# A change to a kernel

A Trainium2 kernel in Tile. Each change is traced through the code before it is run; then its result is given, and at the end why.

## The inputs

From the reference program:

~~~python
D_MODEL = 1024
BATCH = 1
SEQ = 1024
DEPTH = 1
DEC_BATCH = 8
DEC_SEQ = 8
PAST_LEN = 8192
PAGE_SIZE = 128
SSD_EXPAND = 2
SSD_WIDTH = SSD_EXPAND * D_MODEL
SSD_HEAD_DIM = 64
SSD_HEADS = SSD_WIDTH // SSD_HEAD_DIM
SSD_GROUPS = 8
SSD_HEADS_PER_GROUP = SSD_HEADS // SSD_GROUPS
SSD_STATE = 128
SSD_CONV = 4
SSD_CHUNK = 128
SSD_CONV_DIM = SSD_WIDTH + 2 * SSD_GROUPS * SSD_STATE
S5_WIDTH = D_MODEL
S5_GROUP_SIZE = 16
S5_GROUPS = S5_WIDTH // S5_GROUP_SIZE
S5_STATE = 64
DT_MIN = 0.001
DT_MAX = 0.1
NORM_EPS = 1e-6
PROJ_SIZES = (SSD_WIDTH, SSD_CONV_DIM, SSD_HEADS, S5_WIDTH, S5_WIDTH, D_MODEL, D_MODEL)
PROJ_DIM = sum(PROJ_SIZES)
kernel_name = 'hybrid_ssd_s5_gated_decode_step'
_first_inputs = setup_inputs
_narrow_inputs = setup_inputs
~~~

The reference program's inputs, by name, type and shape:

~~~text
x_prompt: float32 [1, 1024, 1024]
x_sample: float32 [8, 8, 1024]
state_conv: float32 [1, 8, 3, 4096]
state_ssm: float32 [1, 8, 32, 64, 128]
state_s5_re: float32 [1, 8, 64, 64]
state_s5_im: float32 [1, 8, 64, 64]
norm_w: float32 [1, 1024]
w_in: float32 [1, 1024, 10272]
conv_w: float32 [1, 4, 4096]
conv_b: float32 [1, 4096]
dt_bias: float32 [1, 32]
A_log: float32 [1, 32]
D_ssd: float32 [1, 32]
ssd_norm_w: float32 [1, 2048]
w_down_ssd: float32 [1, 2048, 1024]
lam_re: float32 [1, 64, 64]
lam_im: float32 [1, 64, 64]
log_dt: float32 [1, 64]
B_re: float32 [1, 64, 64, 16]
B_im: float32 [1, 64, 64, 16]
C_re: float32 [1, 64, 16, 64]
C_im: float32 [1, 64, 16, 64]
D_s5: float32 [1, 1024]
w_glu: float32 [1, 1024, 1024]
b_glu: float32 [1, 1024]
w_down_s5: float32 [1, 1024, 1024]
w_out: float32 [1, 1024, 1024]
final_norm_w: float32 [1024]
~~~

## The kernel

This version passes the check below. Parts that the changes do not touch are left out, as marked.

~~~python
import math
from contextlib import ExitStack
from itertools import chain
import numpy as np
import concourse.bacc as bacc
import concourse.bass as bass
import concourse.tile as tile
from concourse import mybir
from concourse.bass_utils import run_bass_kernel_spmd
F32 = mybir.dt.float32
F32R = mybir.dt.float32r
I32 = mybir.dt.int32
AF = mybir.ActivationFunctionType
ALU = mybir.AluOpType
MUL, ADD, SUB, MAX, MIN = ALU.mult, ALU.add, ALU.subtract, ALU.max, ALU.min
P = 128
TOK = 1088
BLOCKS = ((0, 512), (512, 288), (800, 288))
HALF, QTR = 544, 272
RAW, SQ = 4, 5
EARLY = 5
RATE_S5, RATE_SSD = 1.55, 1.65
WARM = 8
EPS = 1e-6
NOSYNC = mybir.DependencyInfo(mybir.DependencyClass.NoSync, mybir.DependencyReason.DATA)
NEG = -1e30
STORES = {3: ((0, 2), (2, 4), (4, 6), (6, 8)), 5: ((0, 1), (5, 6), (1, 3), (6, 7), (3, 5), (7, 8))}
W_GLU, W_DS5, W_DSSD, W_OUT = 80, 88, 96, 112
C_ID, C_TRI, C_NEG, C_STRI, C_SNEG, C_SBLK, C_SB8, C_EYE, C_ONE, C_R4, C_S3 = 0, 128, 256, 384, 448, 512, 576, 584, 600, 728, 732
NCONST = 736
K_NW, K_CW, K_CB, K_SNW, K_BG, K_DS, K_D5, K_DTB, K_AL, K_FW = 0, 8, 136, 168, 184, 192, 208, 216, 248, 280
NPACK = 288
class Ordered:
    def __init__(self, tc, engine):
        self.tc, self.engine, self.last, self.filler = tc, engine, None, None
    def __getattr__(self, name):
        f = getattr(self.engine, name)
        def call(*args, **kw):
            ins = f(*args, **kw).ins
            if self.last is not None:
                self.tc.add_manual_dep(ins, self.last.name, NOSYNC, reason="order")
            self.last = ins
            if self.filler:
                filler, self.filler = self.filler, None
                next(filler, None)
                self.filler = filler
        return call
class Kernel:
    def __init__(self, ctx, tc, a):
        self.ctx, self.tc, self.a, self.nc = ctx, tc, a, tc.nc
        self.n = 0
        self.pe = Ordered(tc, tc.nc.tensor)
        self.sync0 = Ordered(tc, tc.nc.sync)
        self.side = []
        self.credit = 0.0
        self.sums = None
    def pool(self, name, side=None, **kw):
        p = self.tc.tile_pool(name=name, bufs=1, side=side, reuse_waits="tile", **kw)
        return p
    def name(self, s):
        self.n += 1
        return f"{s}_{self.n}"
    def t(self, pool, shape, tag, bufs=1, dt=F32):
        return pool.tile(shape, dt, tag=tag, bufs=bufs, name=self.name(tag))
    def mm(self, *args, **kw):
        self.pe.matmul(*args, **kw)
    def tr(self, *args):
        self.pe.transpose(*args)
    def psum(self, tag):
        bufs = {"d": 3, "t": 2, "y": 2, "s": 1}[tag]
        return self.pp.tile([P, 512], F32, tag=tag, bufs=bufs, name=self.name("ps" + tag))
    def rsqrt_steps(self, pool, v, shape, tag, V):
        y = self.t(pool, shape, tag + "y")
        w = self.t(pool, shape, tag + "w")
        V.tensor_scalar(y.bitcast(I32), v.bitcast(I32), 1, None, op0=ALU.logical_shift_right)
        yield y
        V.tensor_scalar(y.bitcast(I32), y.bitcast(I32), -1, 0x5F3759DF, op0=MUL, op1=ADD)
        yield y
        V.tensor_scalar(v, v, -0.5, None, op0=MUL)
        yield y
        for _ in range(3):
            V.tensor_tensor(w, v, y, op=MUL)
            yield y
            V.tensor_tensor(w, w, y, op=MUL)
            yield y
            V.scalar_tensor_tensor(y, w, 1.5, y, op0=ADD, op1=MUL)
            yield y
    def rsqrt(self, pool, v, shape, tag, V=None):
        for y in self.rsqrt_steps(pool, v, shape, tag, V or self.nc.vector):
            pass
        return y
    def weights(self, idx, sync=None, S=None, V=None, width=P):
        nc = self.nc
        raw = self.t(self.wp, [P, 8, width], "raw", 2)
        hi = self.t(self.wp, [P, 8, width], "whi", 2, F32R)
        lo = self.t(self.wp, [P, 8, width], "wlo", 2, F32R)
        (sync or nc.sync).dma_start(raw, self.a["wt"][idx] if idx is not None else self.a["wdt"])
        if S is None:
            self.split((hi, lo, raw), nc.scalar, nc.vector)
        return hi, lo, raw
    @staticmethod
    def split(w, S, V):
        hi, lo, raw = w
        S.copy(hi, raw)
        V.tensor_tensor(lo, raw, hi.bitcast(F32), op=SUB)
    def dense(self, idx, xh, xl, evac, width=P, blocks=BLOCKS, w=None, mid=None):
        wh, wl, _ = w or self.weights(idx, width=width)
        n = 8
        for bi, (b0, nb) in enumerate(blocks):
            ps = self.psum("d")
            for k in range(n):
                if mid and k == 4:
                    mid()
                for j, (l, m) in enumerate(((wh, xh), (wl, xh), (wh, xl))):
                    self.mm(ps[:width, :nb], l[:, k % 8], m[k][:, b0:b0 + nb],
                            start=k == 0 and j == 0, stop=k == n - 1 and j == 2)
            evac(bi, b0, nb, ps[:width, :nb])
            yield nb * len(blocks) / TOK if len(blocks) > 1 else 1
    def drive(self, main, rate=0.0):
        for part in main:
            self.credit += rate * (part or 1)
            while self.credit >= 1:
                self.credit -= 1
                self.stage()
    def stage(self):
        while self.side:
            try:
                next(self.side[0])
                return True
            except StopIteration:
                self.side.pop(0)
        return False
    def flush(self):
        while self.stage():
            pass
        self.credit = 0.0
    def cmul_steps(self, E, tmp, shape, ore, oim, ar, ai, br, bi, tag="cm"):
        for o, x, y, op in ((ore, br, bi, SUB), (oim, bi, br, ADD)):
            t1 = self.t(tmp, shape, tag + "1")
            t2 = self.t(tmp, shape, tag + "2")
            E.tensor_tensor(t1, ar, x, op=MUL)
            yield
            E.tensor_tensor(t2, ai, y, op=MUL)
            yield
            E.tensor_tensor(o, t1, t2, op=op)
            yield
    def cmul(self, *args, **kw):
        for _ in self.cmul_steps(*args, **kw):
            pass
    def setup(self):
# ... lines 151 to 155 left out
        self.dp = ctx.enter_context(self.tc.tile_pool(name="dram", bufs=1, space=bass.MemoryType.DRAM))
        self.cn = self.t(self.cp, [P, NCONST], "cn")
        self.pk = self.t(self.cp, [P, NPACK], "pk")
        cn = self.cn
        self.ident = cn[:, C_ID:C_ID + P]
        self.tri = cn[:, C_TRI:C_TRI + P]
        self.neg = cn[:, C_NEG:C_NEG + P]
        self.ones = cn[:, C_ONE:C_ONE + P]
        self.d = {}
        for nm, sh in (("cs", [32, TOK]), ("yz", [16, P, TOK]), ("ssq", [8, TOK]), ("rs", [8, TOK]),
                       ("sz5", [8, P, TOK]), ("ta", [8, P, TOK]), ("tb", [8, P, TOK]), ("mb", [8, P, TOK])):
            self.d[nm] = [self.dp.tile(sh[1:], F32, tag=f"{nm}{i}", name=f"d_{nm}{i}") for i in range(sh[0])] \
                if len(sh) == 3 else self.dp.tile(sh, F32, tag=nm, name=f"d_{nm}")
    def zt(self):
        return self.t(self.sg, [P, 512], "zt", 3)
    def norm_in(self, tiles, dst, V, params):
        nc, a, pk = self.nc, self.a, self.pk
        S, G = Ordered(self.tc, nc.scalar), Ordered(self.tc, nc.gpsimd)
        sync = self.sync0
        self.hh = [self.t(self.hp, [P, TOK], f"hh{k}", dt=F32R) for k in range(8)]
        self.hl = [self.t(self.hp, [P, TOK], f"hl{k}", dt=F32R) for k in range(8)]
        ws, bank, raw = {}, {}, {}
        W = HALF // 4
        nw = lambda k: pk[:, K_NW + k:K_NW + k + 1]
        sl = lambda h: slice(HALF * h, HALF * h + HALF)
        part = lambda h, b: slice(HALF * h + QTR * b, HALF * h + QTR * b + QTR)
        def weight(j, cuts=(0, 8)):
            ws[j] = [self.t(self.wp, [P, 8, P], tag, 2, dt) for tag, dt in (("whi", F32R), ("wlo", F32R), ("raw", F32))]
            for k in zip(cuts, cuts[1:]):
                sync.dma_start(ws[j][2][:, slice(*k)], a["wt"][tiles[j]][:, slice(*k)])
                yield
        def weight_split(j, k0, k1):
            wh, wl, wr = (x[:, k0:k1] for x in ws[j])
            S.copy(wh, wr)
            V.tensor_tensor(wl, wr, wh.bitcast(F32), op=SUB)
        def product(j, h, k):
            wh, wl, _ = ws[j]
            for b in range(2):
                if k == 0:
                    bank[j, h, b] = self.psum("tdyddtyd"[4 * h + 2 * (j % 2) + b])
                for i, (l, m) in enumerate(((wh, self.hh), (wl, self.hh), (wh, self.hl))):
                    self.mm(bank[j, h, b][:, :QTR], l[:, k], m[k][:, part(h, b)], start=k + i == 0, stop=k == 7 and i == 2)
        def pair(j, h, lag):
            for k in range(8 + lag):
# ... lines 200 to 203 left out
                for jj, kk in ((j, k), (j + 1, k - lag)):
                    if kk == 7:
                        for b in range(2):
                            ps = bank[jj, h, b][:, :QTR]
                            if jj < RAW:
                                raw[jj, h, b] = self.t(p0, [P, QTR], "z", 8)
                                S.copy(raw[jj, h, b], ps)
                            else:
                                self.silu_evac(dst[jj], HALF * h + QTR * b, ps)
                yield
        def some(g, n):
            for _ in range(n):
                next(g, None)
        with ExitStack() as st:
# ... lines 218 to 223 left out
            for _ in range(WARM):
                self.mm(acc[0][:, :P], wu, wu, start=True, stop=True)
            xr, sq, half = {}, {}, {}
            rsb = self.t(p0, [P, TOK], "rsb")
            def load(h, k):
                xr[h, k] = self.t(p0, [P, HALF], "x", 16)
                sync.dma_start(xr[h, k], a["xt"][:, k, sl(h)])
            def split_hi(k, h):
                S.activation(self.hh[k][:, sl(h)], xr[h, k], AF.Copy, scale=nw(k))
            def split_lo(k, h):
                V.scalar_tensor_tensor(self.hl[k][:, sl(h)], xr[h, k], nw(k), self.hh[k][:, sl(h)].bitcast(F32), op0=MUL, op1=SUB)
            def square(k, h, E):
                t = sq[h, k] = self.t(p0, [P, HALF], "sq", SQ)
                if E is S:
                    S.activation(t, xr[h, k], AF.Square)
                else:
                    E.tensor_tensor(t, xr[h, k], xr[h, k], op=MUL)
            def add(k, h):
                if k == 0 and h:
                    acc[h] = self.psum("s")
                for j in range(4):
                    self.mm(acc[h][32 * j:32 * j + 32, :W], on, sq[h, k][:, W * j:W * j + W], start=k == 0, stop=k == 7)
            def norms(h):
                v = self.t(p0, [P, W], "v")
                V.tensor_scalar(v, acc[h][:, :W], 1.0 / 1024, EPS, op0=MUL, op1=ADD)
                rs = self.rsqrt(p0, v, [P, W], "r", V)
                half[h] = self.t(p0, [P, 4, W], "sq", SQ)
                V.tensor_tensor(half[h], rs.unsqueeze(1).to_broadcast([P, 4, W]),
                                self.cn[:, C_R4:C_R4 + 4].unsqueeze(2).to_broadcast([P, 4, W]), op=MUL)
            def spread(h, b):
                ps = self.psum("s")
                self.mm(ps[:, :QTR], self.ones, half[h][:, 2 * b:2 * b + 2].rearrange("p j w -> p (j w)"), start=True, stop=True)
                S.copy(rsb[:, part(h, b)], ps[:, :QTR])
            def gates(h, js):
                todo = []
                for j in js:
                    for b in range(2):
                        z, th = raw[j, h, b], self.zt()[:, :QTR]
                        G.tensor_tensor(z, z, rsb[:, part(h, b)], op=MUL)
                        S.activation(th, z, AF.Tanh, scale=0.5)
                        todo.append((z, th, dst[j][:, part(h, b)]))
                        if len(todo) > 1:
                            gate(*todo.pop(0))
                        yield
                gate(*todo.pop())
            def gate(z, th, out):
                V.scalar_tensor_tensor(z, th, 1.0, z, op0=ADD, op1=MUL)
                sync.dma_start(out, z)
            def finish(h):
                def scale(k):
                    (G if h and k % 2 else V).tensor_tensor(xr[h, k], xr[h, k], rsb[:, sl(h)], op=MUL)
                scale(0)
                scale(1)
                for k in range(8):
                    if k < 6:
                        scale(k + 2)
                    split_hi(k, h)
                    split_lo(k, h)
                    yield
            w0 = weight(0, (0, 2, 8))
            sync.dma_start(pk[:, :8], a["pk"][:, :8])
            next(w0)
            load(0, 0)
# ... lines 287 to 289 left out
            for k in range(2, 8):
                load(0, k)
            sync.dma_start(self.cn, a["cn"])
            sync.dma_start(pk[:, 8:], a["pk"][:, 8:])
            for k in range(8):
                load(1, k)
# ... lines 296 to 305 left out
            for k in range(8):
                square(k, 0, S if k in (3, 5, 7) else G)
            for k in range(8):
                split_hi(k, 1)
# ... lines 310 to 312 left out
            A = pair(0, 0, 2)
# ... lines 314 to 323 left out
            A = pair(0, 1, 2)
            for k in range(10):
# ... lines 326 to 331 left out
                if k == 7:
                    for kk in range(4, 8):
                        square(kk, 1, S if kk % 2 else G)
                    weight_split(2, 0, 2)
                    weight_split(2, 2, 8)
# ... lines 337 to 340 left out
            A = pair(2, 0, 4)
# ... lines 342 to 351 left out
            A = pair(2, 1, 4)
# ... lines 353 to 367 left out
        V.filler = None
# ... lines 369 to 371 left out
    def decays(self, p):
        nc, pk, cn = self.nc, self.pk, self.cn
        V, S = nc.vector, nc.scalar
        W = 288
        keep = lambda nm, w=W: self.t(p, [P, w], nm)
        self.dt, self.ncs, self.dec = keep("dt"), keep("ncs"), keep("dec")
        self.etot, self.etots = keep("etot", 256), keep("etots", 256)
        if True:
            dts = self.t(p, [32, 1115], "xc", 8)
            b1, b2 = (self.t(p, [P, TOK], "ysb", 2) for _ in range(2))
# ... lines 382 to 385 left out
            for c in range(9):
                n = P if c < 8 else 64
                self.tr(ps[:n, c * 32:(c + 1) * 32], dts[:, c * P:c * P + n], self.ident[:32, :32])
            dt = self.dt
            bc = lambda c0: pk[:, c0:c0 + 32].unsqueeze(1).to_broadcast([P, 9, 32])
            v3 = lambda x: x.rearrange("p (c h) -> p c h", h=32)
            v, e, s = (b1[:, W * j:W * j + W] for j in range(3))
            s2, q, da = (b2[:, W * j:W * j + W] for j in range(3))
            nc.gpsimd.memset(v[64:, 256:], 0.0)
            V.tensor_tensor(v3(v)[:, :8], v3(ps[:, :W])[:, :8], bc(K_DTB)[:, :8], op=ADD)
            V.tensor_tensor(v[:64, 256:], ps[:64, 256:W], pk[:64, K_DTB:K_DTB + 32], op=ADD)
            V.scalar_tensor_tensor(e, v, -1.0, v, op0=MUL, op1=MAX)
            S.activation(e, e, AF.Exp, scale=-1.0)
# ... lines 399 to 408 left out
            ea = self.t(p, [P, 256], "xdt", 2)[:, :32]
            S.activation(ea, pk[:, K_AL:K_AL + 32], AF.Exp)
            V.scalar_tensor_tensor(v3(da), v3(dt), -1.0, ea.unsqueeze(1).to_broadcast([P, 9, 32]), op0=MUL, op1=MUL)
            dab = self.t(p, [64, 8, 32], "xdt", 2)
            V.tensor_tensor(dab, cn[:64, C_SB8:C_SB8 + 8].unsqueeze(2).to_broadcast([64, 8, 32]),
                            da[:64, 256:].unsqueeze(1).to_broadcast([64, 8, 32]), op=MUL)
            for _ in range(7):
                yield
            row = self.t(p, [32, 1115], "xc", 8)[:, :TOK]
            for c0 in (0, 4):
                ps = self.psum("y")
                for c in range(4):
                    cc = c0 + c
                    self.mm(ps[:32, c * P:(c + 1) * P], da[:, cc * 32:(cc + 1) * 32], self.tri, start=True, stop=True)
                V.tensor_copy(row[:, c0 * P:c0 * P + 512], ps[:32])
            ps = self.psum("s")
            self.mm(ps[:32, :64], da[:64, 256:], cn[:64, C_STRI:C_STRI + 64], start=True, stop=True)
            V.tensor_copy(row[:, 1024:], ps[:32, :64])
            nc.sync.dma_start(self.d["cs"], row)
            yield
            cs = self.psum("t")
            self.mm(cs[:, :256], self.tri, da[:, :256], start=True, stop=True)
            V.tensor_scalar(self.ncs[:, :256], cs[:, :256], -1.0, None, op0=MUL)
            css = self.psum("t")
            self.mm(css[:64, :32], cn[:64, C_STRI:C_STRI + 64], da[:64, 256:], start=True, stop=True)
            V.tensor_scalar(self.ncs[:64, 256:], css[:64, :32], -1.0, None, op0=MUL)
            tot = self.psum("y")
            self.mm(tot[:, :256], self.ones, da[:, :256], start=True, stop=True)
            S.activation(self.etot, tot[:, :256], AF.Exp)
            V.tensor_tensor(self.dec[:, :256], tot[:, :256], self.ncs[:, :256], op=ADD)
            tots = self.psum("y")
            self.mm(tots[:64, :32], cn[:64, C_SBLK:C_SBLK + 64], da[:64, 256:], start=True, stop=True)
            V.tensor_tensor(self.dec[:64, 256:], tots[:64, :32], self.ncs[:64, 256:], op=ADD)
            S.activation(self.dec[:, :256], self.dec[:, :256], AF.Exp)
            S.activation(self.dec[:64, 256:], self.dec[:64, 256:], AF.Exp)
            ts = self.psum("s")
            self.mm(ts[:, :256], self.ones[:64], dab.rearrange("p b h -> p (b h)"), start=True, stop=True)
            S.activation(self.etots, ts[:, :256], AF.Exp)
            yield
    def conv_tile(self, p, idx, mt, out):
        nc = self.nc
        V, S, G = nc.vector, nc.scalar, nc.gpsimd
# ... lines 451 to 454 left out
        def evac(bi, b0, nb, ps):
            if bi < 2:
                S.copy(xp[:, 3 + b0:3 + b0 + nb], ps)
            else:
# ... lines 459 to 464 left out
                W = 1112
# ... lines 466 to 472 left out
    def gate_tile(self, p, idx, out):
        nc = self.nc
        sz = self.t(p, [P, TOK], "sz", 3)
        out.append(sz)
        def evac(bi, b0, nb, ps):
            th = self.zt()
            nc.scalar.activation(th[:, :nb], ps, AF.Tanh, scale=0.5)
            nc.vector.scalar_tensor_tensor(sz[:, b0:b0 + nb], th[:, :nb], 1.0, ps, op0=ADD, op1=MUL)
        yield from self.dense(idx, self.hh, self.hl, evac)
    def silu_evac(self, dst, b0, ps, sync=None):
        nc, nb = self.nc, ps.shape[1]
        th = self.zt()
        nc.scalar.activation(th[:, :nb], ps, AF.Tanh, scale=0.5)
        nc.vector.scalar_tensor_tensor(th[:, :nb], th[:, :nb], 1.0, ps, op0=ADD, op1=MUL)
        (sync or nc.sync).dma_start(dst[:, b0:b0 + nb], th[:, :nb])
    def silu_out(self, idx, dst):
        yield from self.dense(idx, self.hh, self.hl, lambda bi, b0, nb, ps: self.silu_evac(dst, b0, ps))
    def tanh_out(self, idx, dst):
        nc = self.nc
        def evac(bi, b0, nb, ps):
            th = self.zt()
            nc.scalar.activation(th[:, :nb], ps, AF.Tanh, scale=0.5)
            nc.sync.dma_start(dst[:, b0:b0 + nb], th[:, :nb])
        yield from self.dense(idx, self.hh, self.hl, evac)
    def ssd(self, p, g, xcs, szs):
        nc, a = self.nc, self.a
        V, S, G = nc.vector, nc.scalar, nc.gpsimd
# ... lines 500 to 506 left out
        def prepare(c):
            smp = c == 8
            L = 64 if smp else P
# ... lines 510 to 513 left out
            if smp:
                xs = []
                for src in (x0, x1, Bc, Cc):
# ... lines 517 to 519 left out
                    xs.append(d)
            else:
                xs = [s[:, cl] for s in (x0, x1, Bc, Cc)]
            pt = self.psum("t")
            for j in range(3):
                self.tr(pt[:L, j * P:(j + 1) * P], xs[j], self.ident)
            self.mm(pt[:L, 384:384 + L], xs[2], xs[3], start=True, stop=True)
            m = self.t(p, [P, 4, L], "msk", 2)
            ng = self.cn[:64, C_SNEG:C_SNEG + 64] if smp else self.neg
            V.tensor_tensor(m[:L], ea[:L], ng.unsqueeze(1).to_broadcast([L, 4, L]), op=ADD)
            for h in range(4):
                S.activation(m[:L, h], m[:L, h], AF.Exp, bias=self.ncs[:L, hc + h:hc + h + 1])
            bt = None if smp else self.t(p, [P, P], "bt", 2)
            if not smp:
                S.copy(bt, pt[:, 256:384])
            xdt = self.t(p, [P, 256], "xdt", 2)
            V.tensor_tensor(h4(xdt[:L]), h4(pt[:L, :256]), self.dt[:L, hc:hc + 4].unsqueeze(2).to_broadcast([L, 4, 64]), op=MUL)
            xd = self.t(p, [P, 256], "xd", 2)
            G.tensor_tensor(h4(xd[:L]), h4(xdt[:L]), self.dec[:L, hc:hc + 4].unsqueeze(2).to_broadcast([L, 4, 64]), op=MUL)
            V.tensor_tensor(m[:L], m[:L], pt[:L, 384:384 + L].unsqueeze(1).to_broadcast([L, 4, L]), op=MUL)
            if c > 0:
                S.activation(ea, ea, AF.Exp)
                G.tensor_tensor(ea, ea, xs[3].unsqueeze(1).to_broadcast([P, 4, L]), op=MUL)
            bx = smp and [stack(h, pt[:, 256:384], xd) for h in range(2)]
            chunk[c] = (L, hc, cl, xs, ea, m, bt, xdt, xd, bx)
        def stack(h, bs, xd):
            own, other, last = (slice(32 * q, 32 * q + 32) for q in (h, 1 - h, 2))
            b3, x3 = self.t(p, [96, P], "b3", 2, F32R), self.t(p, [96, 256], "x3", 2, F32R)
            S.copy(b3[own], bs[own])
            S.copy(b3[last], bs[own])
            V.tensor_tensor(b3[other], bs[own], b3[own].bitcast(F32), op=SUB)
            S.copy(x3[own], xd[own])
            S.copy(x3[other], xd[own])
            V.tensor_tensor(x3[last], xd[own], x3[own].bitcast(F32), op=SUB)
            bx = self.t(p, [96, 4, P], "bx", 2, F32R)
            V.tensor_tensor(bx, b3.bitcast(F32).unsqueeze(1).to_broadcast([96, 4, P]),
                            self.cn[:96, C_S3:C_S3 + 4].unsqueeze(2).to_broadcast([96, 4, P]), op=MUL)
            return bx, x3
        def outputs(c):
            L, hc, cl, xs, ea, m, bt, xdt, xd, bx = chunk[c]
            smp = c == 8
            if not smp:
                sp = self.psum("s")
                self.mm(sp[:, :256], bt, xd, start=True, stop=True)
                new = self.t(p, [P, 256], "st", 2)
                if c == 0:
                    V.tensor_copy(new, sp[:, :256])
                else:
                    V.tensor_tensor(h4(new), h4(state[0]), self.etot[:, hc:hc + 4].unsqueeze(2).to_broadcast([P, 4, 64]), op=MUL)
                    V.tensor_tensor(new, new, sp[:, :256], op=ADD)
            for q in range(2):
# ... lines 571 to 573 left out
                for h, o in two:
                    self.mm(o, xdt[:L, hs(h)], m[:L, h], start=True, stop=c == 0)
                if smp:
                    for b in range(8):
                        for h, o in two:
                            self.mm(o[:, 8 * b:8 * b + 8], s0[:, b, hs(h)], ea[:, h, 8 * b:8 * b + 8], start=False, stop=b == 7)
                elif c > 0:
                    for h, o in two:
                        self.mm(o, state[0][:, hs(h)], ea[:, h], start=False, stop=True)
                V.scalar_tensor_tensor(ys[q][:, cl], xs[q], self.pk[:, K_DS + 2 * g + q:K_DS + 2 * g + q + 1], yp[:, :L], op0=MUL, op1=ADD)
            if not smp:
                state[0] = new
# ... lines 586 to 589 left out
            s4 = s0.rearrange("p b (h q) -> p b h q", h=4)
            G.tensor_tensor(s4, s4, et.unsqueeze(3).to_broadcast([P, 8, 4, 64]), op=MUL)
        def round_(r):
            bx, x3 = chunk[8][-1][r]
            for tag, b in (("s", 0), ("t", 2)):
                sp = self.psum(tag)
                for j in range(2):
                    self.mm(sp[:, 256 * j:256 * j + 256], bx[:, b + j], x3, start=True, stop=True)
                sv = s0[:, 4 * r + b:4 * r + b + 2].rearrange("p b q -> p (b q)")
                V.tensor_tensor(sv, sv, sp, op=ADD)
# ... lines 600 to 618 left out
        def sums():
            ps = self.psum("s")
            for j in range(4):
                for q in range(2):
                    self.mm(ps[32 * j:32 * j + 32, :272], self.ones[:, :32], xcs[q][:, 272 * j:272 * j + 272], start=q == 0, stop=q == 1)
            r = self.zt()[:, :272]
            S.copy(r, ps[:, :272])
            for j in range(4):
                nc.sync.dma_start(self.d["ssq"][g:g + 1, 272 * j:272 * j + 272], r[32 * j:32 * j + 1])
        self.sums = sums
    def s5_params(self, p, px, V):
        nc, a = self.nc, self.a
        G = nc.gpsimd
# ... lines 632 to 685 left out
        yield
        mag, magm1 = yield from exp(ar, 64, "ex2", True)
        two_pi = 2 * np.pi
        c1 = 6.28125
        c2 = float(np.float32(np.floor((two_pi - c1) * 2 ** 22) / 2 ** 22))
        c3 = float(np.float32(two_pi - c1 - c2))
        def reduce(x):
            n = tm("rn", 32)
            V.tensor_scalar(n, x, 1.0 / two_pi, 12582912.0, op0=MUL, op1=ADD)
            yield
            V.tensor_scalar(n, n, 12582912.0, None, op0=SUB)
            yield
            for c in (c1, c2, c3):
                V.scalar_tensor_tensor(x, n, -c, x, op0=MUL, op1=ADD)
                yield
# ... lines 701 to 705 left out
        V.tensor_scalar(h, ang, 0.5, None, op0=MUL)
        yield
        V.tensor_tensor(h2, h, h, op=MUL)
# ... lines 709 to 714 left out
        V.scalar_tensor_tensor(sn, sn, 1.0, h, op0=ADD, op1=MUL)
# ... lines 716 to 722 left out
        V.scalar_tensor_tensor(sin, cs, 1.0, sn, op0=ADD, op1=MUL)
        yield
        V.tensor_scalar(sin, sin, 2.0, None, op0=MUL)
# ... lines 726 to 728 left out
        V.tensor_scalar(cos, cm1, 1.0, None, op0=ADD)
        yield
        a_re, a_im = tm("a_re"), tm("a_im")
        V.tensor_tensor(a_re, mag, cos, op=MUL)
        yield
        V.tensor_tensor(a_im, mag, sin, op=MUL)
# ... lines 735 to 741 left out
        V.tensor_tensor(den, lr, lr, op=MUL)
        yield
        V.tensor_tensor(t2, li, li, op=MUL)
        yield
        V.tensor_tensor(den, den, t2, op=ADD)
# ... lines 747 to 755 left out
        yield from self.cmul_steps(V, px, [P, 32], cf[:, :32], cf[:, 32:], m_re, a_im[:, :32], il[:, :32], il[:, 32:])
        b3 = lambda x, n=16: x.unsqueeze(2).to_broadcast([P, 32, n])
        self.bb = self.t(p, [P, 2, 32, 16], "bb")
        yield from self.cmul_steps(V, px, [P, 32, 16], self.bb[:, 0], self.bb[:, 1], b3(cf[:, :32]), b3(cf[:, 32:]), bp[:, 0], bp[:, 1])
# ... lines 760 to 798 left out
    def u_tile(self, p, i):
        nc = self.nc
        S = nc.scalar
        ub = self.t(p, [P, 8, 136], "ub", 1)
        def evac(bi, b0, nb, ps):
            npr = min(nb, 1024 - b0)
            S.copy(ub[:, :, 8 + b0 // 8:8 + (b0 + npr) // 8], ps[:, :npr].rearrange("p (c j) -> p j c", j=8))
            if npr < nb:
                S.copy(ub[:, :, 0:8], ps[:, npr:].rearrange("p (c j) -> p j c", j=8))
                nc.sync.dma_start(self.ud[i].rearrange("(j k) g c -> (k g) j c", j=8), ub)
        yield from self.dense(48 + i, self.hh, self.hl, evac)
    def s5(self, p):
        nc, a = self.nc, self.a
        V, S, G = nc.vector, nc.scalar, nc.gpsimd
        B = [dict() for _ in range(9)]
        def kernels(i):
# ... lines 815 to 817 left out
            gd = self.dp.tile([P, 240], F32, tag=f"gd{i}", name=f"d_gd{i}")
            C4 = lambda x: x.unsqueeze(2).to_broadcast([P, 4, 9, 16])
            A4 = lambda x, n: x.unsqueeze(3).to_broadcast([P, 4, n, 16])
            cc = self.cp5[:, :, ps4]
            CA = self.t(p, [P, 2, 4, 9, 16], "CA", 3)
# ... lines 823 to 836 left out
            Bs = b["Bs"] = self.t(p, [P, 2, 4, 8, 16], "Bs")
            B4 = lambda x: x.unsqueeze(2).to_broadcast([P, 4, 8, 16])
            self.cmul(G, p, [P, 4, 8, 16], Bs[:, 0], Bs[:, 1], A4(apr[:, 0], 8), A4(apr[:, 1], 8), B4(bb[:, 0]), B4(bb[:, 1]))
            yield
            kp = self.psum("t")
            for q in range(4):
                for r in range(2):
                    self.mm(kp[32 * q:32 * q + 32, :P], bd[:, r, q], CAf[:, r, q, :P], start=r == 0, stop=r == 1)
            gb = self.t(p, [P, 240], "gb")
            G.memset(gb[:, :112], 0.0)
            V.scalar_tensor_tensor(gb[:, 112:128], self.cn[:, C_EYE:C_EYE + 16], self.pk[:, K_D5 + i:K_D5 + i + 1], kp[:, :16], op0=MUL, op1=ADD)
            V.tensor_copy(gb[:, 128:], kp[:, 16:P])
            nc.sync.dma_start(gd, gb)
# ... lines 850 to 859 left out
        def inputs(i):
            b = B[i]
            ps4 = slice(4 * i, 4 * i + 4)
            U = b["U"] = self.t(p, [P, 8, 136], "U", 2)
            nc.sync.dma_start(U, self.ud[i])
            tb = self.t(p, [P, 2, 4, 8, 16], "tb")
            X4 = lambda x: x.unsqueeze(3).to_broadcast([P, 4, 8, 16])
            Y4 = lambda x: x.unsqueeze(2).to_broadcast([P, 4, 8, 16])
            self.cmul(G, p, [P, 4, 8, 16], tb[:, 0], tb[:, 1], X4(self.e16[:, 0, ps4]), X4(self.e16[:, 1, ps4]),
                      Y4(self.e1[:, 0, ps4]), Y4(self.e1[:, 1, ps4]))
# ... lines 870 to 872 left out
            for q2 in range(2):
                for r in range(2):
                    ps = self.psum("y")
                    for qq in range(2):
                        q = 2 * q2 + qq
                        for e in range(2):
                            self.mm(ps[64 * e:64 * e + 64, 136 * qq:136 * qq + 136], b["bT"][:, r, q, 64 * e:64 * e + 64],
                                    U[:, 2 * q + e], start=True, stop=True)
                    S.copy(bs[:, r, 2 * q2:2 * q2 + 2].rearrange("p q c -> p (q c)"), ps[:, :272])
                yield
# ... lines 883 to 890 left out
            for q in range(4):
                r8 = self.r8[:, 4 * i + q:4 * i + q + 1].to_broadcast([P, P])
                for r in range(2):
                    V.tensor_tensor_scan(sc[:, r, q], r8, br[:, r, q], 0.0, op0=MUL, op1=ADD)
# ... lines 895 to 900 left out
            G.tensor_copy(self.fin[:, :, ps4, 8], Sb[:, :, :, 136])
            a8 = lambda r: self.ap[:, r, ps4, 8].unsqueeze(2).to_broadcast([P, 4, 8])
            s0 = self.st0[:, :, ps4]
            fs = self.t(p, [P, 2, 4, 8], "fs")
# ... lines 905 to 907 left out
        def outputs(i):
# ... lines 909 to 911 left out
            for q in range(4):
                ps = [self.psum("y") for _ in range(2)]
                for e in range(2):
                    self.mm(ps[e][:, :136], Tp[:, 2 * q + e], U[:, 2 * q + e], start=True, stop=False)
                for r in range(2):
                    for e in range(2):
                        rs = slice(64 * e, 64 * e + 64)
                        self.mm(ps[e][:, :136], CAf[rs, r, q, 16:], Sb[rs, r, q, :136], start=False, stop=r == 1)
                for e in range(2):
                    S.copy(yb[:, 2 * q + e], ps[e][:, :136])
                yield
            nc.sync.dma_start(self.yd[i], yb)
        def run(g, n=99):
            for _, _ in zip(range(n), g):
                yield
# ... lines 927 to 946 left out
    def gelu_tile(self, p, i):
        nc = self.nc
        V, S = nc.vector, nc.scalar
        yl = self.t(p, [P, 8, 136], "yl", 2)
        nc.sync.dma_start(yl, self.yd[i].rearrange("(i k) g c -> (k g) i c", i=8))
        yg = self.t(p, [P, TOK], "yg", 1)
        S.activation(yg[:, :1024].rearrange("p (c j) -> p j c", j=8), yl[:, :, 8:], AF.Gelu_apprx_tanh)
        S.activation(yg[:, 1024:].rearrange("p (c j) -> p j c", j=8), yl[:, :, :8], AF.Gelu_apprx_tanh)
        S.copy(self.yh[i], yg)
        V.tensor_tensor(self.yl[i], yg, self.yh[i].bitcast(F32), op=SUB)
    def glu(self, p, gh, gl):
        nc, pk = self.nc, self.pk
        V, S, G = nc.vector, nc.scalar, nc.gpsimd
        bh = self.t(p, [P, 8], "bh")
        V.tensor_scalar(bh, pk[:, K_BG:K_BG + 8], 0.5, None, op0=MUL)
        for m in range(8):
            sz = self.t(p, [P, TOK], "sz", 2)
            nc.sync.dma_start(sz, self.d["sz5"][m])
            y = self.t(p, [P, TOK], "y", 1)
            G.tensor_tensor(y, self.yh[m].bitcast(F32), self.yl[m].bitcast(F32), op=ADD)
            G.tensor_tensor(sz, sz, y, op=MUL)
            def evac(bi, b0, nb, ps):
                sl = slice(b0, b0 + nb)
                t = self.zt()[:, :nb]
                S.activation(t, ps, AF.Tanh, scale=0.5, bias=bh[:, m:m + 1])
                V.scalar_tensor_tensor(t, t, 1.0, sz[:, sl], op0=ADD, op1=MUL)
                S.activation(gh[m][:, sl], t, AF.Copy, scale=0.25)
                V.scalar_tensor_tensor(gl[m][:, sl], t, 0.25, gh[m][:, sl].bitcast(F32), op0=MUL, op1=SUB)
            yield from self.dense(W_GLU + m, self.yh, self.yl, evac)
    def down_s5(self, gh, gl):
        nc = self.nc
        for m in range(8):
            def evac(bi, b0, nb, ps):
                sl = slice(b0, b0 + nb)
                tb = self.zt()[:, :nb]
                nc.sync.dma_start(tb, self.d["tb"][m][:, sl])
                nc.vector.scalar_tensor_tensor(tb, tb, 1.0, ps, op0=ADD, op1=MUL)
                nc.sync.dma_start(self.d["mb"][m][:, sl], tb)
            yield from self.dense(W_DS5 + m, gh, gl, evac)
    def group_norms(self, p):
        nc = self.nc
        V = nc.vector
        v = self.t(p, [P, 68], "gv")
        flat = lambda d: d.rearrange("g t -> (g t)").rearrange("(p c) -> p c", c=68)
        nc.sync.dma_start(v, flat(self.d["ssq"]))
        V.tensor_scalar(v, v, 1.0 / 256, EPS, op0=MUL, op1=ADD)
        r = self.rsqrt(p, v, [P, 68], "gn")
        nc.sync.dma_start(flat(self.d["rs"]), r)
    def yn_block(self, p, t0, hs, ls):
        nc = self.nc
        V, S = nc.vector, nc.scalar
        for k in range(16):
            if k % 2 == 0:
                rb = self.t(p, [P, HALF], "rb", 2)
                nc.sync.dma_start(rb, self.d["rs"][k // 2:k // 2 + 1, t0:t0 + HALF].partition_broadcast(P).rearrange("p o t -> p (o t)"))
            yz = self.t(p, [P, HALF], "yz", 3)
            nc.sync.dma_start(yz, self.d["yz"][k][:, t0:t0 + HALF])
            V.scalar_tensor_tensor(yz, yz, self.pk[:, K_SNW + k:K_SNW + k + 1], rb, op0=MUL, op1=MUL)
            h, l = self.t(p, [P, HALF], "ynh", 16, F32R), self.t(p, [P, HALF], "ynl", 16, F32R)
            S.copy(h, yz)
            V.tensor_tensor(l, yz, h.bitcast(F32), op=SUB)
            hs.append(h)
            ls.append(l)
            yield
    def down_ssd(self, p, t0, yn, mh, ml):
        nc = self.nc
        V, S = nc.vector, nc.scalar
        for m in range(8):
            ta, mb = self.t(p, [P, HALF], "ta", 2), self.t(p, [P, HALF], "mb", 2)
            nc.sync.dma_start(ta, self.d["ta"][m][:, t0:t0 + HALF])
            nc.sync.dma_start(mb, self.d["mb"][m][:, t0:t0 + HALF])
            ps = [self.psum("d") for _ in range(2)]
            for half in range(2):
                wh, wl, _ = self.weights(W_DSSD + 2 * m + half)
                for q in range(2):
                    qs = slice(QTR * q, QTR * q + QTR)
                    for k in range(8):
                        yh, yl = (c[8 * half + k][:, qs] for c in yn)
                        for j, (l, r) in enumerate(((wh, yh), (wl, yh), (wh, yl))):
                            self.mm(ps[q][:, :QTR], l[:, k], r, start=half + k + j == 0, stop=half == 1 and k == 7 and j == 2)
                    if half == 1:
                        V.scalar_tensor_tensor(ta[:, qs], ta[:, qs], 1.0, ps[q][:, :QTR], op0=ADD, op1=MUL)
                        V.tensor_tensor(ta[:, qs], ta[:, qs], mb[:, qs], op=ADD)
                        S.activation(mh[m][:, qs], ta[:, qs], AF.Copy, scale=0.5)
                        V.scalar_tensor_tensor(ml[m][:, qs], ta[:, qs], 0.5, mh[m][:, qs].bitcast(F32), op0=MUL, op1=SUB)
                    yield
    def out_proj(self, p, t0, mh, ml, last):
        nc, a = self.nc, self.a
        V, S, G = nc.vector, nc.scalar, nc.gpsimd
        xo = [self.t(p, [P, 8, QTR], "xo", 2) for _ in range(2)]
        for q in range(2):
            nc.sync.dma_start(xo[q], a["xt"][:, :, t0 + QTR * q:t0 + QTR * q + QTR])
        acc, rp, rc = [None, None], {}, {}
        W = QTR // 4
        todo = []
        V, S, sync = (Ordered(self.tc, e) for e in (V, S, nc.sync))
        def add(q, m, sq):
            if m == 0:
                acc[q] = self.psum("y")
            for j in range(4):
                self.mm(acc[q][32 * j:32 * j + 32, :W], self.ones[:, :32], sq[:, W * j:W * j + W], start=m == 0, stop=m == 7)
        def norm(q):
            v = self.t(p, [P, W], "fv", 2)
            V.tensor_scalar(v, acc[q][:, :W], 1.0 / 1024, EPS, op0=MUL, op1=ADD)
            for rs in self.rsqrt_steps(p, v, [P, W], "fr", V):
                yield
            ex[q] = self.t(p, [P, 4, W], "fx", 2)
            V.tensor_tensor(ex[q], rs.unsqueeze(1).to_broadcast([P, 4, W]),
                            self.cn[:, C_R4:C_R4 + 4].unsqueeze(2).to_broadcast([P, 4, W]), op=MUL)
        def spread(q):
            rp[q] = self.psum("t")
            self.mm(rp[q][:, :QTR], self.ones, ex[q].rearrange("p j w -> p (j w)"), start=True, stop=True)
        def result(q, n):
            rc[q] = self.zt()
            S.copy(rc[q][:, :QTR], rp[q][:, :QTR])
            for i in range(8):
                fw, o = self.pk[:, K_FW + i:K_FW + i + 1], xo[q][:, i]
                if i < n:
                    V.scalar_tensor_tensor(o, o, fw, rp[q][:, :QTR], op0=MUL, op1=MUL)
                else:
                    G.tensor_scalar(o, o, fw, 1.0, op0=MUL, op1=MUL)
                    G.tensor_tensor(o, o, rc[q][:, :QTR], op=MUL)
            for i in STORES[n]:
                sync.dma_start(a["y"][:, slice(*i), t0 + QTR * q:t0 + QTR * q + QTR], xo[q][:, slice(*i)])
        ws, ex, first = {}, {}, []
        order = [(m, q) for m in range(8) for q in range(2)]
        if last:
            order[12:] = [(6, 0), (7, 0), (6, 1), (7, 1)]
        for m, q in order:
            if m not in ws:
                ws[m] = self.weights(W_OUT + m)
            def evac(_, b0, nb, ps):
                o = xo[q][:, m]
                V.tensor_tensor(o, o, ps, op=ADD)
                for _ in chain(*first):
                    pass
                sq = self.zt()
                S.activation(sq[:, :nb], o, AF.Square)
                if todo:
                    add(*todo.pop())
                todo.append((q, m, sq))
            def mid():
                add(*todo.pop())
                if m == 6:
                    first.append(norm(0))
                    for _ in zip(range(EARLY), first[0]):
                        pass
            yield from self.dense(None, mh, ml, evac, blocks=((QTR * q, QTR),), w=ws[m], mid=mid if last and m > 5 and q else None)
        def end():
            if last:
                spread(0)
                result(0, 3)
            add(*todo.pop())
            for q in (1,) if last else (0, 1):
                for _ in norm(q):
                    pass
                yield
                spread(q)
                result(q, 5)
        self.ending = end()
    def build(self):
        nc, a = self.nc, self.a
        self.setup()
        right, left = ExitStack(), ExitStack()
        self.hp = right.enter_context(self.pool("hT", side="right"))
        self.ud = [self.dp.tile([P, 8, 136], F32, tag=f"ud{i}", name=f"d_ud{i}") for i in range(8)]
        self.yd = [self.dp.tile([P, 8, 136], F32, tag=f"yd{i}", name=f"d_yd{i}") for i in range(8)]
        p = left.enter_context(self.pool("s5", side="left"))
        V = Ordered(self.tc, nc.vector)
        with ExitStack() as sx:
            params = self.s5_params(p, sx.enter_context(self.pool("s5x", side="left")), V)
            start = self.norm_in([56 + m for m in range(6)], self.d["sz5"], V, params)
            next(start)
            self.side = [params]
            self.drive(start, 2)
            for m in range(6, 8):
                self.drive(self.silu_out(56 + m, self.d["sz5"][m]), 10)
            self.flush()
        py = left.enter_context(self.pool("s5y", side="left"))
        for i in range(8):
            if i == 0:
                self.side = [self.s5(py)]
            self.drive(self.u_tile(py, i), RATE_S5 if i else 0.67)
        for m in range(8):
            self.drive(self.tanh_out(64 + m, self.d["ta"][m]), RATE_S5)
        self.flush()
        left.close()
        p = left.enter_context(self.pool("ssd", side="left"))
        self.cso = self.t(p, [P, 32, 9, 3], "cso")
        nc.sync.dma_start(self.cso, a["cst"])
        self.cwh = self.t(p, [P, 160], "cwh")
        nc.vector.tensor_scalar(self.cwh, self.pk[:, K_CW:K_CW + 160], 0.5, None, op0=MUL)
        dec = self.decays(p)
        for _ in range(3):
            next(dec)
        self.side = [dec]
        for g in range(8):
            xcs, szs = [], []
            for j in range(4):
                self.drive(self.conv_tile(p, 6 * g + j, (2 * g, 2 * g + 1, 16 + g, 24 + g)[j], xcs), RATE_SSD)
            for j in range(2):
                self.drive(self.gate_tile(p, 6 * g + 4 + j, szs), RATE_SSD)
            self.flush()
            self.side = [self.ssd(p, g, xcs, szs)]
        nc.sync.dma_start(a["conv"], self.cso)
        for m in range(5):
            self.drive(self.tanh_out(72 + m, self.d["tb"][m]), RATE_SSD)
        self.flush()
        self.sums()
        left.close()
        p = left.enter_context(self.pool("y5", side="left"))
        self.yh = [self.t(p, [P, TOK], f"yh{k}", dt=F32R) for k in range(8)]
        self.yl = [self.t(p, [P, TOK], f"yl{k}", dt=F32R) for k in range(8)]
        with ExitStack() as st:
            p = st.enter_context(self.pool("y5x", side="left"))
            for k in range(8):
                self.gelu_tile(p, k)
            for m in range(5, 8):
                self.drive(self.tanh_out(72 + m, self.d["tb"][m]))
        right.close()
        pg = right.enter_context(self.pool("y5g", side="right"))
        gh = [self.t(pg, [P, TOK], f"gh{k}", dt=F32R) for k in range(8)]
        gl = [self.t(pg, [P, TOK], f"gl{k}", dt=F32R) for k in range(8)]
        with ExitStack() as st:
            self.drive(self.glu(st.enter_context(self.pool("glu", side="left")), gh, gl))
        left.close()
        p = left.enter_context(self.pool("yn", side="left"))
        self.group_norms(p)
        yn = [], []
        self.side = [self.yn_block(p, 0, *yn)]
        self.drive(self.down_s5(gh, gl), 0.75)
        self.flush()
# ... lines 1179 to 1194 left out
def _consts():
# ... lines 1196 to 1202 left out
    same = j[:, None] // 8 == j[None, :] // 8
# ... lines 1204 to 1210 left out
    c[:96, C_S3:C_S3 + 4] = (i[:96] % 32)[:, None] // 8 == np.arange(4)[None, :]
    c[:, C_R4:C_R4 + 4] = i[:, None] == 32 * np.arange(4)[None, :]
    return c
_PERM = (np.arange(8)[:, None, None] * 128 + np.arange(8)[None, None, :] * 16 + np.arange(16)[None, :, None]).reshape(-1)
def _tiles(w):
    K, M = w.shape
    return w.reshape(K // P, P, M // P, P).transpose(2, 1, 0, 3)
def _pairs(v):
    r = v.reshape((32, 2) + v.shape[1:])
    return np.ascontiguousarray(r.transpose((1, 2, 0) + tuple(range(3, r.ndim))).reshape((P, 32) + v.shape[2:]))
def host_in(x_prompt, x_sample, state_conv, state_ssm, state_s5_re, state_s5_im, norm_w, w_in,
# ... lines 1222 to 1236 left out
    col = lambda v: np.asarray(v).reshape(-1, P).T
    pk = np.zeros((P, NPACK), np.float32)
    pk[:, K_NW:K_NW + 8] = col(f(norm_w)[0])
    pk[:, K_CW:K_CW + 128] = f(conv_w)[0].reshape(4, 32, P).transpose(2, 1, 0).reshape(P, 128)
    pk[:, K_CB:K_CB + 32] = col(f(conv_b)[0])
    pk[:, K_SNW:K_SNW + 16] = col(f(ssd_norm_w)[0])
    pk[:, K_BG:K_BG + 8] = col(f(b_glu)[0][_PERM])
    pk[:, K_DS:K_DS + 16] = col(np.repeat(f(D_ssd)[0], 64))
    pk[:, K_D5:K_D5 + 8] = col(f(D_s5)[0])
    pk[:, K_FW:K_FW + 8] = col(f(final_norm_w))
    pk[:, K_DTB:K_DTB + 32] = f(dt_bias)[0][None]
    pk[:, K_AL:K_AL + 32] = f(A_log)[0][None]
    grp = lambda v: _pairs(f(v)[0])
    s5p = np.stack([grp(lam_re), grp(lam_im), _pairs(np.repeat(f(log_dt)[0][:, None], 64, axis=1))], axis=1)
# ... lines 1251 to 1257 left out
    xt = x.T.reshape(8, P, TOK).transpose(1, 0, 2)
    return {"wt": wt, "wdt": wdt, "xt": xt, "cn": _consts(), "pk": pk, "cst": cst, "s0": s0,
            "s5p": s5p, "s5b": s5b, "s5c": s5c, "s5s": s5s}
_OUTS = {"y": (P, 8, TOK), "conv": (P, 32, 9, 3), "ssm_p": (8, P, 256), "ssm_s": (8, P, 8, 256), "s5o": (P, 2, 32, 9)}
def host_out(r):
    y = np.asarray(r["y"]).transpose(2, 1, 0).reshape(TOK, 1024)
    cv = np.asarray(r["conv"]).transpose(2, 3, 1, 0).reshape(9, 3, 4096)
    sp = np.asarray(r["ssm_p"]).transpose(0, 2, 1).reshape(1, 1, 32, 64, P)
    ss = np.asarray(r["ssm_s"]).transpose(2, 0, 3, 1).reshape(1, 8, 32, 64, P)
    s5 = np.asarray(r["s5o"]).reshape(2, 64, 2, 32, 9).transpose(2, 4, 3, 0, 1).reshape(2, 9, 64, 64)
    c = np.ascontiguousarray
    return (c(y[:1024].reshape(1, 1024, 1024)), c(y[1024:].reshape(8, 8, 1024)), c(cv[:1][None]), c(sp),
            c(s5[0, 8:][None]), c(s5[1, 8:][None]), c(cv[1:][None]), c(ss), c(s5[0, :8][None]), c(s5[1, :8][None]))
def build(tc, nc, a, **kw):
    with ExitStack() as ctx:
        Kernel(ctx, tc, a).build(**kw)
def kernel(**inputs):
    arrays = {k: np.ascontiguousarray(v) for k, v in host_in(**inputs).items()}
    nc = bacc.Bacc("TRN2", target_bir_lowering=False, num_devices=1)
    a = {k: nc.dram_tensor(k, v.shape, mybir.dt.from_np(v.dtype), kind="ExternalInput").ap() for k, v in arrays.items()}
    for k, s in _OUTS.items():
        a[k] = nc.dram_tensor(k, s, F32, kind="ExternalOutput").ap()
    with tile.TileContext(nc) as tc:
        build(tc, nc, a)
    r = run_bass_kernel_spmd(nc, [arrays], core_ids=[0])
    return host_out(r.results[0])
~~~

## The check

Each version is built for the chip and then run in the instruction-level simulator with its race detector on. The run must end, and the outputs must be finite and agree with the reference within bounds. A version can fail by a data race, a semaphore race, a deadlock, NaN or inf, wrong values, a read of memory that it has not written, or a refusal by the build. The simulator fills memory that was never written with NaN and refuses most reads of bytes that still belong to an earlier tile. Tile gives a tile its slot at its first write; tiles of one tag take their slots in the order in which the code first writes them, while other ready work may be reordered; a deadlock over slots is found when the kernel is built. The race detector takes semaphore waits and drains, with what follows from them, as order. Queue order serves between TensorE's matmuls and transposes, except in the row-tile case below; on another engine it does not order a compute instruction's write after an earlier compute instruction's read, whatever the distance. It also counts as data races, when nothing orders them, two engines on one PSUM bank and 32-partition quadrant, reads included; two matmuls from different row tiles of one tiling mode into one bank and quadrant; and two Pool instructions in which different Q7 cores both read or both write the same 16 partitions, the cores being counted from each operand's start partition. A wait on an engine's compute instruction covers its earlier compute instructions. Most reads of SBUF or PSUM bytes last written under another tensor's name are refused, padding included.

## Change 1, to the kernel above

~~~diff
--- before.py
+++ after.py
@@ -24,7 +24,7 @@
 EPS = 1e-6
 NOSYNC = mybir.DependencyInfo(mybir.DependencyClass.NoSync, mybir.DependencyReason.DATA)
 NEG = -1e30
-STORES = {3: ((0, 2), (2, 4), (4, 6), (6, 8)), 5: ((0, 1), (5, 6), (1, 3), (6, 7), (3, 5), (7, 8))}
+STORES = {2: ((0, 2), (2, 4), (4, 6), (6, 8)), 5: ((0, 1), (5, 6), (1, 3), (6, 7), (3, 5), (7, 8))}
 W_GLU, W_DS5, W_DSSD, W_OUT = 80, 88, 96, 112
 C_ID, C_TRI, C_NEG, C_STRI, C_SNEG, C_SBLK, C_SB8, C_EYE, C_ONE, C_R4, C_S3 = 0, 128, 256, 384, 448, 512, 576, 584, 600, 728, 732
 NCONST = 736
@@ -1039,7 +1039,9 @@
         acc, rp, rc = [None, None], {}, {}
         W = QTR // 4
         todo = []
-        V, S, sync = (Ordered(self.tc, e) for e in (V, S, nc.sync))
+        sync = Ordered(self.tc, nc.sync)
+        if last:
+            V, S = Ordered(self.tc, V), Ordered(self.tc, S)
         def add(q, m, sq):
             if m == 0:
                 acc[q] = self.psum("y")
@@ -1048,27 +1050,25 @@
         def norm(q):
             v = self.t(p, [P, W], "fv", 2)
             V.tensor_scalar(v, acc[q][:, :W], 1.0 / 1024, EPS, op0=MUL, op1=ADD)
-            for rs in self.rsqrt_steps(p, v, [P, W], "fr", V):
-                yield
-            ex[q] = self.t(p, [P, 4, W], "fx", 2)
-            V.tensor_tensor(ex[q], rs.unsqueeze(1).to_broadcast([P, 4, W]),
-                            self.cn[:, C_R4:C_R4 + 4].unsqueeze(2).to_broadcast([P, 4, W]), op=MUL)
+            for rs[q] in self.rsqrt_steps(p, v, [P, W], "fr", V):
+                yield
         def spread(q):
             rp[q] = self.psum("t")
-            self.mm(rp[q][:, :QTR], self.ones, ex[q].rearrange("p j w -> p (j w)"), start=True, stop=True)
+            for j in range(4):
+                self.mm(rp[q][:, W * j:W * j + W], self.ones[32 * j:32 * j + 32], rs[q][32 * j:32 * j + 32], start=True, stop=True)
         def result(q, n):
+            for i in range(n):
+                o = xo[q][:, i]
+                V.scalar_tensor_tensor(o, o, self.pk[:, K_FW + i:K_FW + i + 1], rp[q][:, :QTR], op0=MUL, op1=MUL)
             rc[q] = self.zt()
             S.copy(rc[q][:, :QTR], rp[q][:, :QTR])
-            for i in range(8):
-                fw, o = self.pk[:, K_FW + i:K_FW + i + 1], xo[q][:, i]
-                if i < n:
-                    V.scalar_tensor_tensor(o, o, fw, rp[q][:, :QTR], op0=MUL, op1=MUL)
-                else:
-                    G.tensor_scalar(o, o, fw, 1.0, op0=MUL, op1=MUL)
-                    G.tensor_tensor(o, o, rc[q][:, :QTR], op=MUL)
+            for i in range(n, 8):
+                o = xo[q][:, i]
+                G.tensor_scalar(o, o, self.pk[:, K_FW + i:K_FW + i + 1], 1.0, op0=MUL, op1=MUL)
+                G.tensor_tensor(o, o, rc[q][:, :QTR], op=MUL)
             for i in STORES[n]:
                 sync.dma_start(a["y"][:, slice(*i), t0 + QTR * q:t0 + QTR * q + QTR], xo[q][:, slice(*i)])
-        ws, ex, first = {}, {}, []
+        ws, rs, first = {}, {}, []
         order = [(m, q) for m in range(8) for q in range(2)]
         if last:
             order[12:] = [(6, 0), (7, 0), (6, 1), (7, 1)]
@@ -1095,7 +1095,7 @@
         def end():
             if last:
                 spread(0)
-                result(0, 3)
+                result(0, 2)
             add(*todo.pop())
             for q in (1,) if last else (0, 1):
                 for _ in norm(q):
~~~

### Trace

1. The diff, hunk by hunk.
- Hunk 1: the `STORES` key 3 becomes key 2, with the same slices.
- Hunk 2a: `V` and `S` are wrapped in `Ordered` only when `last`; `sync` is always wrapped.
- Hunk 2b: `norm` binds the rsqrt result to `rs[q]` (tag "fry") and drops `ex[q]` (tag "fx") with its masked multiply.
- Hunk 2c: `spread` issues four matmuls into `rp[q]` (PSUM tag "t"), with operands at partitions `32*j` and output columns `W*j`.
- Hunk 2d: `result` issues the VectorE part first, then the ScalarE copy to `rc[q]` (tag "zt"), then the GpSimd part.
- Hunk 2e: the dict `ex` is replaced by `rs`.
- Hunk 3: `result(0, 3)` becomes `result(0, 2)`.

2. `STORES` and the split. The calls are `result(0, 2)` and `result(q, 5)`, and both keys exist. For n=2, VectorE scales i=0,1 and GpSimd scales i=2..7. The stores (0,2),(2,4),(4,6),(6,8) cover all eight rows of `xo[q]`. For n=5 the slices (0,1),(5,6),(1,3),(6,7),(3,5),(7,8) also cover 0..7 once each. Each store reads `xo[q]` after traced writes, so Tile adds the waits. The loops `range(n)` and `range(n, 8)` leave no row unscaled.

3. Names. `ws, rs, first = {}, {}, []` runs before `norm` is first called from `mid` or `end`. `for rs[q] in ...` is legal Python and stores `y` on each yield. `rsqrt_steps` yields the same `y` twelve times (3 + 3×3). In the `last` path `mid` at m=6, q=1 takes `EARLY` = 5 steps, and the next `evac` drains the rest through `chain(*first)`. All writes of `y` are therefore traced before `spread(0)` in `end`.

4. Do the values survive without the mask? `W = QTR // 4` = 68. `add` writes `acc[q][32j:32j+32, :68]` with `self.ones[:, :32]` as the stationary operand. All 32 partitions of quadrant j hold the same sum for tokens 68j..68j+67.
- Old code: `C_R4[i, j] = (i == 32*j)` kept one partition per quadrant. The 128-row ones matmul then gave r for each token exactly once.
- New code: `self.mm(rp[q][:, 68j:68j+68], self.ones[32j:32j+32], rs[q][32j:32j+32])` contracts over K = 32 partitions of ones. The output is the sum of 32 equal values, 32·r.

The constants `1.0 / 1024` and `EPS` in `norm` are unchanged, and no factor 1/32 appears in `result`. This takes `self.ones` as holding 1.0, which `add` and the old `spread` both need. The filling line in `_consts` is left out, but the diff does not touch it. If the run reached the end, `y` would be 32 times too large: finite and wrong.

5. The tiling of the four new matmuls. The shapes are lhsT [32, 128], rhs [32, 68] and out [128, 68]. The Trainium skill, "TensorE: Matmul & The Clock Gate", states that the row of a tile position comes from the partition where lhsT and rhs start, at 0/32/64/96, and that such matmuls run concurrently.
- j=0: row tile 0, columns 0..67, bytes 0..271.
- j=1: row tile 32, columns 68..135.
- j=2: row tile 64, columns 136..203.
- j=3: row tile 96, columns 204..271, ending at byte 1088 of 2048.

Both operands start on the same partition each time, and the output starts at partition 0. The four start positions are the ones that page lists as legal, so the printed operands give no ground for a refusal. All four have the same 32×128 tiling mode.

6. Do those four share a bank and quadrant? `rp[q] = self.psum("t")` is one `[P, 512]` fp32 tile, which is one 2 KiB bank. Each matmul writes `rp[q][:, ...]`, all 128 partitions, so every one touches all four quadrants of that bank. The Trainium skill, "PSUM — Partial Sum Buffer", says different row tiles may not access one bank at the same time and that software must synchronise them. It also says disjoint columns in the same bank and quadrant still collide.

7. What orders them? `self.mm` goes through `self.pe`, whose `Ordered.call` adds only a `NOSYNC` edge: a fixed queue order with no semaphore. The column ranges are disjoint, so there is no data dependency between j and j+1. For two TensorE instructions on one bank Tile gives queue order only. The check accepts queue order on TensorE except across row tiles of one tiling mode in one bank and quadrant. All four wait on the same last VectorE write of `rs[q]`, which orders each after VectorE and not after one another. No drain or wait lies between them. The pair j=0, j=1 is thus a PSUM bank conflict of the kind the detector counts, and it arises on every schedule.

8. Contrast with the neighbours. `add` places four matmuls in one bank, but with K = 128 from partition 0 and outputs on separate quadrants, so they are column tiles. In `s5.outputs` the row halves `rs = slice(64 * e, 64 * e + 64)` write `ps[e]`, two separate tiles. The removed `spread` was a single K = 128 matmul with no partner.

9. `start=True` on each of the four clears written-bits over the bank but leaves the data. Nothing accumulates afterwards, and columns 0..271 are all written before `rp[q][:, :QTR]` is read. The flags do no harm to the values.

10. Slots of "fry", bufs 1. It is now held until `spread(q)` reads it, and no longer only until `ex` is formed.
- Not `last`: the order is norm(0), spread(0), result(0), norm(1). The first write of the second `y` waits for the matmuls of `spread(0)`. Those need only the first `y` and a "t" bank. `add(*todo.pop())` is queued on TensorE before them and needs only `sq`. No cycle forms.
- `last`: spread(0) and result(0, 2) are traced before `add` and `norm(1)`, so the matmuls of `spread(0)` free the slot before the VectorE chain asks again.

The caller of `out_proj` and of `self.ending` is in the left-out lines of `build`, so interleaving there is not traced.

11. Reordered `result`. VectorE reads of `rp[q]` and the ScalarE copy touch one bank of one tile. Tile serialises a same-bank pair of two engines within a tensor, whichever is traced first. `rc[q]` is written by `S.copy` before GpSimd reads `rc[q][:, :QTR]`. The "zt" slot it takes (bufs 3) is freed by the earlier `add` matmuls, which do not depend on `result`.

12. Dropping `Ordered` for the half that is not `last` removes only `NoSync` edges. Data and slot waits remain Tile's. `Ordered.call` returns nothing and no caller uses a return value, so the plain engines serve as well. SBUF use shrinks by the "fx" slots.

13. Weighing. Two faults are certain. The bank conflict among the row-tiled matmuls of `spread` (steps 5 to 7) is met when the first `spread(0)` executes. The factor of 32 (step 4) would show only in the comparison after the run. The conflict comes first, so the forecast is a data race on the PSUM bank of `rp[0]`, with wrong values next in rank.

Verdict before the run: it fails with a data race (chance of passing: 2 in 100).

### Result

The version failed with a data race.

~~~text
PsumBankConflict: PSUM bank conflict (core 0): PE WRITE(pst_2689_17305) and the earlier PE WRITE(pst_2689_17305) both use PSUM bank 1, partitions 0-31, and nothing orders them: the earlier instruction is PE instruction #10284 and engine PE is only synchronized with PE instructions through #10207. PSUM collision: two Tensor Engine matmuls from different row tiles (stationary operands at SBUF partitions 0 and 32, tiling mode 32x128) write the same PSUM bank quadrant (partitions 0-127 and 0-127) without ordering. The PE array runs different row tiles of one tiling mode concurrently; on trn2 this is NRT error 1004 (PSUM_COLLISION) at 4 or more fp32 columns per matmul and silently wrong sums at 1-2 columns.
Prior Instruction I-17306 :  PE Matmult out=[dt.float32@pst_2689_17305_set:[[512, 128], [1, 68]]] in=[dt.float32@fry_2680_17203_set:[[68, 32], [1, 68]], dt.float32@cn_1_69_set+600:[[736, 32], [1, 128]]] start_tensor_calc=True stop_tensor_calc=True tile_size=(32, 128) tile_position=(0, 0) 
Current Instruction I-17307 :  PE Matmult out=[dt.float32@pst_2689_17305_set+68:[[512, 128], [1, 68]]] in=[dt.float32@fry_2680_17203_set+2176:[[68, 32], [1, 68]], dt.float32@cn_1_69_set+24152:[[736, 32], [1, 128]]] start_tensor_calc=True stop_tensor_calc=True tile_size=(32, 128) tile_position=(32, 0) 
~~~

## Trying a fix

Steps 5 to 7 found this fault: I-17306 and I-17307 are the j=0 and j=1 matmuls of spread, at tile positions (0, 0) and (32, 0), both into pst_2689_17305. Step 4's factor 32 stands behind it. A repair needs full K = 128 matmuls that each pick one partition.

~~~diff
--- before.py
+++ after.py
@@ -1039,4 +1039,6 @@
         acc, rp, rc = [None, None], {}, {}
         W = QTR // 4
+        sel = self.t(p, [P, 4, P], "sel")
+        G.tensor_copy(sel, self.cn[:, C_R4:C_R4 + 4].unsqueeze(2).to_broadcast([P, 4, P]))
         todo = []
         sync = Ordered(self.tc, nc.sync)
@@ -1056,5 +1058,5 @@
             rp[q] = self.psum("t")
             for j in range(4):
-                self.mm(rp[q][:, W * j:W * j + W], self.ones[32 * j:32 * j + 32], rs[q][32 * j:32 * j + 32], start=True, stop=True)
+                self.mm(rp[q][:, W * j:W * j + W], sel[:, j], rs[q], start=True, stop=True)
         def result(q, n):
             for i in range(n):
~~~

All four matmuls now start at partition 0 with K = 128, so no row tiles remain. Row 32*j of sel[:, j] is one and the others zero, so each output is r once. The sel tile takes 2048 bytes per partition against 2176 given up by the two fx slots. Its slot is reused like that of xo, likely after the earlier ending. The remaining risk is the looser engine order in the half that is not last. Chance of passing: 84 in 100.

The patched version passed the check.

The pass confirms the cause: the four matmuls now use the full array from partition 0, where TensorE queue order serves. It also bears out that each token gets r once, though the patched version was not run on a chip. The patch cures the fault. The sentence that a repair needs full K = 128 matmuls was too strict: K = 32 row tiles could also stay if each wrote a PSUM tile of its own and the factor 32 were taken out. The patch gives up the K = 32 row tiles and most of the space freed by "fx", and adds one GpSimd copy per `out_proj` call. The reuse of the `sel` slot was argued from left-out lines of `build`; the build found no deadlock.

## Why change 1 failed

The rule stands in the message and in the Trainium skill, "PSUM — Partial Sum Buffer": different row tiles of one tiling mode must not write one bank and quadrant unsynchronised. That page reports error 1004 at 4 or more fp32 columns, and each of these matmuls writes 68, so the fault is one that a chip can meet. Before the change one K = 128 matmul over the masked `ex[q]` filled `rp[q]`, so no second row tile existed.

The trace in hindsight. The forecast was right. Steps 5 to 7 decided it, and step 7 named the pair j=0, j=1 that the message reports. Step 4 rested on a left-out line of `_consts` for `self.ones` holding 1.0, and its factor of 32 was not run, since the race ended the run. Step 10 left the caller of `self.ending` in `build` untraced. The result shows that the build accepted the row-tiled operands of step 5. The patched version keeps the "fry" slot use, the reordered `result` and the dropped `Ordered`, which settles steps 10 to 12 for the check.

To carry over. When a change slices the stationary and moving operands at different partitions so that matmuls with no wait between them become different row tiles of one tiling mode, check whether their outputs share a PSUM bank and quadrant: disjoint columns and TensorE queue order do not separate them. When a mask before a ones-matmul is removed, recount how many equal partitions the contraction now sums.
